# A change to a kernel

A Trainium2 kernel in Tile. Each change is traced through the code before it is run; then its result is given, and at the end why.

## The inputs

From the reference program:

~~~python
D_MODEL = 1024
BATCH = 1
SEQ = 1024
DEPTH = 2
CHUNK = 64
Q_BLOCK = 128
N_EVEN = (DEPTH + 1) // 2
N_ODD = DEPTH // 2
MLA_HEADS = 8
MLA_Q_LORA = 384
MLA_KV_LORA = 256
MLA_NOPE = 64
MLA_ROPE = 32
MLA_V = 64
SB_HEADS = 8
SB_HEAD_DIM = 64
SB_W = SB_HEADS * SB_HEAD_DIM
AB_WIDTH = MLA_HEADS * MLA_V + SB_W
AB_IN = MLA_Q_LORA + MLA_KV_LORA + MLA_ROPE + 3 * SB_W + AB_WIDTH
DIFF_HEADS = 8
DIFF_HEAD_DIM = 64
DIFF_QK = DIFF_HEADS * 2 * DIFF_HEAD_DIM
DIFF_WIDTH = DIFF_HEADS * 2 * DIFF_HEAD_DIM
DIFF_IN = 2 * DIFF_QK + 2 * DIFF_WIDTH
REL_BUCKETS = 32
REL_MAX_DIST = 128
ROPE_THETA = 10000.0
NORM_EPS = 1e-6
SUBLN_EPS = 1e-5
NEG_INF = -1e30
kernel_name = 'hybrid_mla_stickbreak_diffattn_encoder'
_drawn_inputs = setup_inputs
def setup_inputs(seed: int = 0) -> dict:
    key = jax.random.key(seed)
    ks = jax.random.split(key, 24)
    nrm = lambda k, shape, s: jax.random.normal(k, shape, jnp.float32) * s
    D = D_MODEL
    return {
        'x': nrm(ks[0], (BATCH, SEQ, D), 1.0),
        'c': nrm(ks[1], (BATCH, D), 1.0),
        'pos_offset': (jax.random.randint(ks[2], (BATCH,), 0, 64) * CHUNK).astype(jnp.int32),
        'rel_bias_table': nrm(ks[3], (REL_BUCKETS, DIFF_HEADS), 0.5),
        'ada_w': nrm(ks[4], (DEPTH, D, 3 * D), D ** -0.5),
        'ada_b': nrm(ks[5], (DEPTH, 3 * D), 0.01),
        'norm_g': 1.0 + nrm(ks[6], (DEPTH, D), 0.01),
        'final_g': 1.0 + nrm(ks[7], (D,), 0.01),
        'ab_w_in': nrm(ks[8], (N_EVEN, D, AB_IN), D ** -0.5),
        'ab_q_norm_g': 1.0 + nrm(ks[9], (N_EVEN, MLA_Q_LORA), 0.01),
        'ab_kv_norm_g': 1.0 + nrm(ks[10], (N_EVEN, MLA_KV_LORA), 0.01),
        'ab_w_uq': nrm(ks[11], (N_EVEN, MLA_Q_LORA, MLA_HEADS * (MLA_NOPE + MLA_ROPE)), MLA_Q_LORA ** -0.5),
        'ab_w_ukv': nrm(ks[12], (N_EVEN, MLA_KV_LORA, MLA_HEADS * (MLA_NOPE + MLA_V)), MLA_KV_LORA ** -0.5),
        'ab_w_out': nrm(ks[13], (N_EVEN, AB_WIDTH, D), AB_WIDTH ** -0.5),
        'dif_w_in': nrm(ks[14], (N_ODD, D, DIFF_IN), D ** -0.5),
        'dif_lam_q1': nrm(ks[15], (N_ODD, DIFF_HEAD_DIM), 0.1),
        'dif_lam_k1': nrm(ks[16], (N_ODD, DIFF_HEAD_DIM), 0.1),
        'dif_lam_q2': nrm(ks[17], (N_ODD, DIFF_HEAD_DIM), 0.1),
        'dif_lam_k2': nrm(ks[18], (N_ODD, DIFF_HEAD_DIM), 0.1),
        'dif_subln_g': 1.0 + nrm(ks[19], (N_ODD, 2 * DIFF_HEAD_DIM), 0.01),
        'dif_w_out': nrm(ks[20], (N_ODD, DIFF_WIDTH, D), DIFF_WIDTH ** -0.5),
    }
def setup_inputs(seed=0):
    import zlib
    import numpy as np
    out = dict(_drawn_inputs(seed))
    spreads = {}
    factors = {'ada_b': 4.59,
     'norm_g': 8.0,
     'final_g': 34.347,
     'ab_q_norm_g': 8.0,
     'ab_kv_norm_g': 8.0,
     'dif_lam_q1': 4.693,
     'dif_lam_k1': 6.304,
     'dif_lam_q2': 4.985,
     'dif_lam_k2': 8.0,
     'dif_subln_g': 64.0,
     'rel_bias_table': 3.043}
    for name, (base, spread) in spreads.items():
        noise = np.random.default_rng([zlib.crc32(name.encode()), seed]).standard_normal(out[name].shape)
        drawn = base * np.exp(spread * noise) if base else spread * noise
        out[name] = __import__('jax').numpy.asarray(drawn.astype(out[name].dtype))
    for name, factor in factors.items():
        out[name] = (out[name] * factor).astype(out[name].dtype)
    return out
~~~

## The kernel

This version passes the check below. Parts that the changes do not touch are left out, as marked.

~~~python
import math
from contextlib import ExitStack
import numpy as np
import concourse.bass as bass
import concourse.tile as tile
from concourse import mybir
from concourse.masks import make_identity
from concourse._compat import with_exitstack
F32 = mybir.dt.float32
F32R = mybir.dt.float32r
BF16 = mybir.dt.bfloat16
I32 = mybir.dt.int32
AF = mybir.ActivationFunctionType
ALU = mybir.AluOpType
AX = mybir.AxisListType
PSUM = bass.MemoryType.PSUM
DRAM = bass.MemoryType.DRAM
P = 128
D = 1024
S = 1024
KC = D // P
NT = S // P
NB_AB = 22
NEG = -1e30
ORDER = (4, 0, 5, 1, 6, 2, 7, 3)
LAM_INIT = 0.8 - 0.6 * math.exp(-0.3)
NREL = 1152
NZB = 4
VB0 = 2
EH = "pool"
EL = "pool"
N_FILL = (3, 3, 3, 3, 2, 2, 4, 4)
QB1 = 3
N_AHEAD = ((0, "vs", 1), (1, "zt", 2), (4, "w_st", 2), (5, "w_st", 2))
SC = "avavavvv"
LOK = lambda k, g: k in (0, 7)
WLO = ("vec", "pool")
PT1 = 3
ZB1 = 2
INV_FREQ = (
# ... lines 41 to 45 left out
BUCKET_STARTS = (
# ... lines 47 to 51 left out
def _two_pi_parts():
    rest = 2.0 * math.pi
    parts = []
    for _ in range(3):
        m, e = math.frexp(rest)
        part = math.ldexp(math.floor(m * 1024.0) / 1024.0, e)
        parts.append(part)
        rest -= part
    parts.append(rest)
    return parts
@with_exitstack
def kernel_body(ctx, tc, a, out):
    nc = tc.nc
    mm = nc.tensor.matmul
    def dma(dst, src):
        dst = dst.bitcast(F32) if dst.dtype == F32R else dst
        src = src.bitcast(F32) if src.dtype == F32R else src
        return nc.sync.dma_start(dst, src)
    const = ctx.enter_context(tc.tile_pool(name="const", bufs=1))
    wpool = ctx.enter_context(tc.tile_pool(name="wpool", bufs=2))
    rpool = ctx.enter_context(tc.tile_pool(name="rpool", bufs=16))
    dram = ctx.enter_context(tc.tile_pool(name="dram", bufs=1, space=DRAM))
    ps_s = ctx.enter_context(tc.tile_pool(name="ps_s", bufs=3, space=PSUM))
    ps_t = ctx.enter_context(tc.tile_pool(name="ps_t", bufs=2, space=PSUM))
    ps_v = ctx.enter_context(tc.tile_pool(name="ps_v", bufs=1, space=PSUM))
    ps_d = ctx.enter_context(tc.tile_pool(name="ps_d", bufs=2, space=PSUM))
    def res(name, dt=F32R):
        return rpool.tile([P, S], dt, name=name, tag="res")
    def s_bank():
        return ps_s.tile([P, 512], F32, name="sc", tag="sc")
    def t_bank():
        return ps_t.tile([P, 512], F32, name="tr", tag="tr")
    def v_bank():
        return ps_v.tile([P, 512], F32, name="pv", tag="pv")
    def d_bank():
        return ps_d.tile([P, 512], F32, name="psd", tag="psd")
    zs_d = dram.tile([4, P, S], F32, name="zs_d")
    yh_d = [dram.tile([8, P, S], F32, name=f"yh{i}_d") for i in range(2)]
    yl_d = [dram.tile([8, P, S], F32, name=f"yl{i}_d") for i in range(2)]
    cqh_d = dram.tile([3, P, S], F32, name="cqh_d")
    cql_d = dram.tile([3, P, S], F32, name="cql_d")
    ckh_d = dram.tile([2, P, S], F32, name="ckh_d")
    ckl_d = dram.tile([2, P, S], F32, name="ckl_d")
    tq_d = dram.tile([2, P, S], F32, name="tq_d")
    rq_d = dram.tile([NT, P], F32, name="rq_d")
    rkv_d = dram.tile([NT, P], F32, name="rkv_d")
    krot_d = dram.tile([P, S], F32, name="krot_d")
    xp_d = dram.tile([S, D], F32, name="xp_d")
    x1_d = dram.tile([S, D], F32, name="x1_d")
    rel_r = dram.tile([8, NREL], F32, name="rel_r")
    rel_d = dram.tile([8, 24, NREL], F32, name="rel_d")
    rin_d = dram.tile([8, NT, P], F32, name="rin_d")
    rst_d = dram.tile([8, NT, P], F32, name="rst_d")
    gate_d = dram.tile([2, D], F32, name="gate_d")
    smalls = const.tile([P, 82], F32, name="smalls")
# ... lines 107 to 109 left out
    identf = const.tile([P, P], F32, name="identf")
    make_identity(nc, identf)
    identb = const.tile([P, P], BF16, name="identb")
    make_identity(nc, identb)
    ones_sq = const.tile([P, P], F32, name="ones_sq")
    nc.gpsimd.memset(ones_sq, 1.0)
    ones = ones_sq[:, 0:1]
    mask_sb = const.tile([P, P], BF16, name="mask_sb")
# ... lines 118 to 120 left out
    mask_ch = const.tile([P, P], BF16, name="mask_ch")
    nc.gpsimd.memset(mask_ch, 0.0)
    nc.gpsimd.memset(mask_ch[0:64, 64:128], NEG)
    modc = [const.tile([P, 16], F32, name=f"modc{i}") for i in range(2)]
    gsc = [const.tile([P, 8], F32, name=f"gsc{i}") for i in range(2)]
    c_act = const.tile([P, 8], F32, name="c_act")
    neglam = const.tile([P, 1], F32, name="neglam")
    subgl = const.tile([P, 1], F32, name="subgl")
    def sub(eng, out_, x_, y_):
        return (nc.vector if eng == "vec" else nc.gpsimd).tensor_tensor(out_, x_, y_, op=ALU.subtract)
    def split(hi, lo, src, eng_hi="act", eng_lo="vec"):
        if eng_hi == "act":
            nc.scalar.copy(hi, src)
        else:
            (nc.vector if eng_hi == "vec" else nc.gpsimd).tensor_copy(hi, src)
        return sub(eng_lo, lo, src, hi.bitcast(F32))
    def wprep(src, n=1024, eng_hi="act", eng_lo="pool", alloc=None):
        st = wpool.tile([P, 1024], F32, name="w_st", tag="w_st")
        dma(st[:, :n], src)
        alloc = alloc or (lambda name: wpool.tile([P, 1024], F32R, name=name, tag=name))
        hi, lo = alloc("w_hi"), alloc("w_lo")
        split(hi[:, :n], lo[:, :n], st[:, :n], eng_hi, eng_lo)
        return hi[:, :n], lo[:, :n]
    def mm3(ps, sh, sl, mh, ml, start, stop):
        mm(ps, sh, mh, start=start, stop=False)
        mm(ps, sh, ml, start=False, stop=False)
        mm(ps, sl, mh, start=False, stop=stop)
    def dense_fm(w, rhs, evac, bank=None):
        wh, wl = (t.rearrange("p (k c) -> p k c", c=P) for t in w)
        nk = len(rhs)
        for half in range(2):
            ps = (bank or d_bank)()
            sl = slice(half * 512, half * 512 + 512)
            for k in range(nk):
                mm3(ps, wh[:, k, :], wl[:, k, :], rhs[k][0][:, sl], rhs[k][1][:, sl], k == 0, k == nk - 1)
            evac(ps, half, sl)
    def rstd_cols(pool, ss, n, scale, eps, name, extra=None):
        h, r, t = (pool.tile([P, n], F32, name=name + x, tag=name + x, bufs=2) for x in "hrt")
        if extra is None:
            nc.vector.tensor_scalar(h, ss, scale, eps, op0=ALU.mult, op1=ALU.add)
        else:
            nc.vector.scalar_tensor_tensor(t, extra, eps, extra, op0=ALU.mult, op1=ALU.mult)
            nc.vector.scalar_tensor_tensor(h, ss, scale, t, op0=ALU.mult, op1=ALU.add)
        ri = r.bitcast(I32)
        nc.vector.tensor_scalar(ri, h.bitcast(I32), 1, None, op0=ALU.logical_shift_right)
        nc.vector.tensor_scalar(ri, ri, -1, 0x5F3759DF, op0=ALU.mult, op1=ALU.add)
        nc.vector.tensor_scalar(h, h, -0.5, None, op0=ALU.mult)
        for _ in range(3):
            nc.vector.tensor_mul(t, r, r)
            nc.vector.tensor_mul(t, t, h)
            nc.vector.scalar_tensor_tensor(r, t, 1.5, r, op0=ALU.add, op1=ALU.mult)
        return r
    def row_out(pool, cols, n, dst, bank):
        tr = bank()
        nc.tensor.transpose(tr[0:n, 0:P], cols, identf)
        row = pool.tile([16, P], F32, name="row", tag="row", bufs=2)
        nc.vector.tensor_copy(row[0:n], tr[0:n, 0:P])
        dma(dst, row[0:n])
    def row_bc(src, n):
        o = src.rearrange("(o t) p -> o (t p)", o=1)
        if src.shape[0] == NT:
            return o.to_broadcast([n, S])
        return o.rearrange("o (b x) -> o b x", b=2).to_broadcast([n, 2, 256])
    def cols_bc(dg, cols, bank):
        ps = bank()
        for n in range(4):
            sl = slice(n * P, n * P + P)
            nc.vector.tensor_scalar(dg[:, sl], identf, cols[:, n:n + 1], None, op0=ALU.mult)
            mm(ps[:, sl], ones_sq, dg[:, sl], start=True, stop=True)
        return ps
    def row_sums(tile_of, nt, bank):
        ps = bank()
        for t in range(nt):
            mm(ps[:, t:t + 1], tile_of(t), ones, start=True, stop=True)
        return ps[:, 0:nt]
    def modulate(pool, hT, layer, k, sl, src, eng_hi, eng_lo):
        hf = pool.tile([P, 512], F32, name="hf", tag="hf", bufs=3)
        nc.scalar.activation(hf, src, AF.Identity, scale=gsc[layer][:, k:k + 1], bias=modc[layer][:, k:k + 1])
        return split(hT[k][0][:, sl], hT[k][1][:, sl], hf, eng_hi, eng_lo)
    def mod_finish(layer):
        nc.vector.tensor_scalar(gsc[layer], modc[layer][:, 8:16], 1.0, None, op0=ALU.add)
        nc.vector.tensor_mul(gsc[layer], gsc[layer], ng[:, layer * 8:layer * 8 + 8])
    def z_evac(z, func, scale):
        def evac(ps, half, sl):
            nc.scalar.activation(z[:, sl], ps, func, scale=scale)
            if func == AF.Sigmoid:
                nc.vector.tensor_mul(z[:, sl], z[:, sl], ps)
            else:
                nc.vector.scalar_tensor_tensor(z[:, sl], z[:, sl], 1.0, ps, op0=ALU.add, op1=ALU.mult)
        return evac
    def v_evac(vs, scale=None):
        def evac(ps, half, sl):
            if scale is None:
                nc.scalar.copy(vs[:, sl], ps)
            else:
                nc.vector.tensor_mul(vs[:, sl], ps, scale[:, sl])
        return evac
    def v_rows(vs, hi, lo, n):
        for g in range(2):
            tr = t_bank()
            for j in range(4):
                nc.tensor.transpose(tr[:, j * P:(j + 1) * P], vs[:, (4 * g + j) * P:(4 * g + j + 1) * P], identf)
            src = tr.rearrange("p (t e d) -> p t e d", t=4, e=n)
            nc.scalar.copy(hi(g), src)
            sub("vec", lo(g), src, hi(g).bitcast(F32))
    def v_pair(vs, vt):
        v_rows(vs, lambda g: vt[:, 4 * g:4 * g + 4, 0::3, :], lambda g: vt[:, 4 * g:4 * g + 4, 1:3, :], 2)
    def pieces(i):
        L = P * (i + 1)
        if i < 4:
            return [(0, L, max(256, L))]
        return [(0, 512, 512), (512, L - 512, max(256, L - 512))]
    def scores(i, pairs, mask):
        q = slice(i * P, i * P + P)
        got = []
        for lo_, n, nn in pieces(i):
            ps = s_bank()
            diag = mask is not None and lo_ <= i * P < lo_ + n
            for m, (st, mv) in enumerate(pairs):
                mm(ps[:, :nn], st[:, q], mv[:, lo_:lo_ + nn], start=m == 0, stop=not diag and m == len(pairs) - 1)
            if diag:
                mm(ps[:, i * P - lo_:i * P - lo_ + P], identb, mask, start=False, stop=True)
            got.append((ps[:, :n], slice(lo_, lo_ + n)))
        return got
    def transpose_chunk(c, pa, pb):
        tiles = []
        for j in range(c + 1):
            tr = t_bank()
            lo_ = 0 if j < c else P
            if j < c:
                nc.tensor.transpose(tr[:, 0:P], pa[:, (2 * j + 1) * P:(2 * j + 2) * P], identf)
            nc.tensor.transpose(tr[:, P:256], pb[:, (2 * j + 1) * P:(2 * j + 2) * P], identf)
            nc.tensor.transpose(tr[:, 256:384], pa[:, 2 * j * P:(2 * j + 1) * P], identf)
            nc.tensor.transpose(tr[:, 384:512], pb[:, 2 * j * P:(2 * j + 1) * P], identf)
            th = pools["pt"].tile([P, 512], F32R, name="pt_h", tag="pt_h")
            tl = pools["pt"].tile([P, 512], F32R, name="pt_l", tag="pt_l")
            if j == c:
                nc.gpsimd.memset(th[:, 0:P].bitcast(F32), 0.0)
                nc.gpsimd.memset(tl[:, 0:P].bitcast(F32), 0.0)
            split(th[:, lo_:], tl[:, lo_:], tr[:, lo_:], "act", "vec")
            tiles.append((th, tl))
        return tiles
    def pv_chunk(dst, tiles, passes):
        n = len(tiles)
        for j, tt in enumerate(tiles):
            for m in range(2):
                kb = 2 * j + 1 - m
                ps_ = passes(kb)
                for x, (st, w) in enumerate(ps_):
                    mm(dst, st, tt[w][:, m * 256:m * 256 + 256],
                       start=j == 0 and m == 0 and x == 0,
                       stop=j == n - 1 and m == 1 and x == len(ps_) - 1)
    def run_heads(weights_fn, passes, done, mid=None):
        pt = {}
        pv = None
        for idx, i in enumerate(ORDER):
            pt[i] = weights_fn(i)
            if mid is not None and idx in (3, 7):
                mid(idx // 4)
            if idx in (2, 3, 6, 7):
                c = i // 2
                b = 0 if c < 2 else 1
                if idx in (2, 6):
                    pv = v_bank()
                tiles = transpose_chunk(c, pt[2 * c], pt[2 * c + 1])
                pv_chunk(pv[:, b * 256:b * 256 + 256], tiles, passes)
                if idx in (3, 7):
                    done(pv, 0 if idx == 3 else 1)
    def w_tile(i):
        if i < 4:
            return pools["pw"].tile([P, 512], F32, name="f0", tag="f0", bufs=2)
        return pools["pw"].tile([P, 1024], F32, name="g0", tag="g0", bufs=3)
    def u_tile(i):
        if i < 4:
            return pools["pu"].tile([P, 514], F32, name="f1", tag="f1", bufs=2)
        return pools["pu"].tile([P, 1026], F32, name="g1", tag="g1", bufs=2)
    def qk_dense(w, hT, b_t, bank=None):
        a_t = pools["qk"].tile([P, S], F32R, name="qk_a", tag="qk_a")
        k_t = pools["qk"].tile([P, S], F32R, name="qk_k", tag="qk_k")
        def evac(ps, half, sl):
            split(a_t[:, sl], k_t[:, sl], ps, "act", "vec")
        dense_fm(w, hT, evac, bank)
        dma(b_t[0:64], k_t[0:64])
        dma(k_t[0:64], a_t[64:128])
        dma(a_t[64:128], a_t[0:64])
        return a_t, b_t, k_t
    def zero_lo(n, pool):
        ts = [pool.tile([P, S], F32R, name=f"qk_b{j}", tag=f"qk_b{j}", bufs=1) for j in range(n)]
        for t_ in ts:
            nc.gpsimd.memset(t_[64:128].bitcast(F32), 0.0)
        return ts
    def half_passes(vt, e):
        st = lambda kb: vt[:, kb, 2 * e:2 * e + 2, :].rearrange("p s d -> p (s d)")
        return lambda kb: [(st(kb), 0), (st(kb), 1)]
    def par_view(ap, par):
        return ap.rearrange("p (b c x) -> p c b x", b=2, c=2)[:, par]
    def halves(ap):
        return ap.rearrange("p (b x) -> p b x", b=2)
    def col(i):
        return (i // 2) % 2 * 4 + i // 4 * 2 + i % 2
    def put_y(layer, blk, par, y, keep, pool, tag_h, tag_l, bufs):
        if keep is not None:
            split(halves(keep[par][0]), halves(keep[par][1]), y, "act", "vec")
            return
        yh = pool.tile([P, 512], F32R, name="yh", tag=tag_h, bufs=bufs)
        yl = pool.tile([P, 512], F32R, name="yl", tag=tag_l, bufs=bufs)
        split(halves(yh), halves(yl), y, "act", "pool")
        dma(par_view(yh_d[layer][blk], par), halves(yh))
        dma(par_view(yl_d[layer][blk], par), halves(yl))
    def keep_y():
        return [(pools["qk"].tile([P, S], F32R, name="y_h", tag="qk_a")[:, :512],
                 pools["qk"].tile([P, S], F32R, name="y_l", tag="qk_k")[:, :512]) for _ in range(2)]
    def finish_half(pool, pv, par, e, ot):
        mine = slice(0, 64) if e == 0 else slice(64, 128)
        other = slice(64, 128) if e == 0 else slice(0, 64)
        cp = pool.tile([P, 512], F32, name="cp", tag="cp", bufs=1)
        nc.scalar.copy(cp[mine], pv[other])
        nc.vector.tensor_tensor(par_view(ot, par)[mine], halves(pv)[mine], halves(cp)[mine], op=ALU.add)
    def load_wo(layer, half, f2s, alloc, gate, eng):
        wo = {}
        for f2 in f2s:
            st = wpool.tile([P, 1024], F32, name="w_st", tag="w_st")
            dma(st, a[f"wo{layer}"][half, f2])
            st2 = st.rearrange("p (x c) -> p x c", x=2)
            for x in range(2):
                eng.tensor_tensor(st2[:, x], st2[:, x], gate, op=ALU.mult)
            hi = alloc(f"wo{layer}{half}h{f2}")
            lo = alloc(f"wo{layer}{half}l{f2}")
            split(hi, lo, st, "act", "pool")
            for x in range(2):
                wo[2 * f2 + x] = (hi[:, x * 512:x * 512 + 512], lo[:, x * 512:x * 512 + 512])
        return wo
    def load_y(layer, t, f0, n, pool=None):
        yt = []
        for src, nm in ((yh_d[layer], "hi"), (yl_d[layer], "lo")):
            if pool is None:
                y_ = wpool.tile([P, 1024], F32R, name="w_" + nm, tag="w_" + nm)
            else:
                y_ = pool.tile([P, 4 * P], F32R, name="y_" + nm, tag="y_" + nm, bufs=2)
            y_ = y_.rearrange("p (f c) -> p f c", c=P)[:, :n, :]
            dma(y_, src[f0:f0 + n, :, t * P:t * P + P].rearrange("f p c -> p f c"))
            yt.append(y_)
        return {f0 + j: (yt[0][:, j, :], yt[1][:, j, :]) for j in range(n)}
    def rows_of(y2, t, f):
        o = col(t) % 4 * P
        return {f: tuple(y_[:, o:o + P] for y_ in y2[col(t) // 4])}
    def cycle_bank():
        cyc[0] += 1
        return (s_bank, s_bank, s_bank, d_bank, d_bank)[cyc[0] % 5]()
    def out_half(ys, wo, fs, x_, xr, bank):
        ps = bank()
        for n, f in enumerate(fs):
            mm3(ps, ys[f][0], ys[f][1], wo[f][0], wo[f][1], n == 0, n == len(fs) - 1)
        nc.vector.tensor_tensor(x_, ps, xr, op=ALU.add)
    def load_gate(pool, layer, half):
        g = pool.tile([P, 512], F32, name="gate", tag="gate", bufs=1)
        dma(g, gate_d[layer:layer + 1, half * 512:half * 512 + 512].to_broadcast([P, 512]))
        return g
    def ada_sweep(pool, src, acc):
        for kk in range(KC):
            st = pool.tile([P, 2048], F32, name="ada_st", tag="ld", bufs=NLD)
            src(st, slice(kk * P, (kk + 1) * P))
            for q in range(4):
                s_, a_ = (t[:, q * 512:q * 512 + 512] for t in (st, acc))
                if kk == 0:
                    nc.vector.tensor_scalar(a_, s_, c_act[:, 0:1], None, op0=ALU.mult)
                else:
                    nc.vector.scalar_tensor_tensor(a_, s_, c_act[:, kk:kk + 1], a_, op0=ALU.mult, op1=ALU.add)
            yield kk
    def ada_cols(dst, bias, acc):
        ps = t_bank()
        for n in range(16):
            mm(ps[:, n:n + 1], acc[:, n * P:n * P + P], ones, start=True, stop=True)
        nc.vector.tensor_tensor(dst.rearrange("p (i n) -> p i n", n=8), ps[:, 0:16].rearrange("p (i n) -> p i n", n=8), bias, op=ALU.add)
    pools = {}
    cyc = [0]
    NLD = 6
    X_TAGS = [("lsq0", 1), ("lsq1", 1), ("lsq2", 1), ("zb", 2), ("zb", 2), ("lat_h", 2), ("lat_h", 2), ("lat_l", 2)]
    hT = [(res(f"h0h{k}"), res(f"h0l{k}")) for k in range(KC)]
    with tc.tile_pool(name="a0", bufs=1, reuse_waits="tile") as a0:
        sgc = a0.tile([P, 8], F32, name="sgc")
# ... lines 402 to 404 left out
        def ada_load(k):
            ada_st[k] = a0.tile([P, KC, 256], F32, name="ada_st", tag="ld", bufs=NLD)
            dma(ada_st[k].rearrange("p r c -> p (r c)"), a["ada_k"][k])
            return ada_st[k]
        xts = []
        junka = a0.tile([P, 2, D], F32, name="junka", tag="acc")
        for g in range(2):
            ss = a0.tile([P, 4], F32, name="ss", tag="ss", bufs=2)
            for j in range(4):
                t = 4 * g + j
                tag, bufs = X_TAGS[t]
                xt = a0.tile([P, D], F32, name="xt", tag=tag, bufs=bufs)
                dma(xt, a["x"][t * P:t * P + P, :])
                if j % 2:
                    junk = a0.tile([P, D], F32, name="junk", tag="junk")
# ... lines 420 to 433 left out
        def ada_block(k):
            st = ada_st[k] if k in ada_st else ada_load(k)
            ac = a0.tile([P, 256], F32, name="ack", tag="ack", bufs=2)
# ... lines 437 to 453 left out
        w3 = a0.tile([P, 2, 1024], F32R, name="w3", tag="acc")
# ... lines 455 to 464 left out
        w4 = a0.tile([P, 2, 1024], F32R, name="w4", tag="ld", bufs=NLD)
        wk = [wprep(a["w0"][19], alloc=lambda name: w4[:, 0 if name == "w_hi" else 1, :])]
        tab = a0.tile([32, 8], F32, name="tab")
        dma(tab, a["tab"])
        rows = a0.tile([8, NREL], F32, name="rows", tag="junk")
        for s3 in range(3):
            cl = slice(s3 * 384, s3 * 384 + 384)
            oh = a0.tile([32, 512], F32, name="oh", tag="hf", bufs=3)
# ... lines 473 to 477 left out
        def ada_rest():
            def src(st, r):
                dma(st[:, 0:1024], a["ada_w"][0, r, 2048:3072])
                dma(st[:, 1024:2048], a["ada_w"][1, r, 2048:3072])
            bias = adab.rearrange("p (i n) -> p i n", n=8)
            for n in range(2):
                acc = a0.tile([P, 2048], F32, name="acc", tag="acc")
                yield from ada_sweep(a0, src if n == 0 else lambda st, r: dma(st, a["ada_w"][1, r, 0:2048]), acc)
                if n == 0:
                    gt = a0.tile([P, 16], F32, name="gt")
# ... lines 488 to 492 left out
        def more(n):
            with tc.issue_after(ready.ins), tc.issue_after(behind.ins):
                for _ in range(n):
                    next(rest, None)
        def latent(nblk, w_first, gain, hi_d, lo_d, row_d, banks=None):
            tags = [("lsq0", 1), ("lsq1", 1), ("lsq2", 1)] if banks else [("zb", 2)] * 2
            sq = [a0.tile([P, S], F32, name="lsq", tag=tag, bufs=bufs) for tag, bufs in tags]
            for b in range(nblk):
                lh = a0.tile([P, S], F32R, name="lat_h", tag="lat_h", bufs=2)
                ll = a0.tile([P, S], F32R, name="lat_l", tag="lat_l", bufs=2)
                def evac(ps, half, sl):
                    nc.scalar.activation(sq[b][:, sl], ps, AF.Square)
                    nc.scalar.activation(lh[:, sl], ps, AF.Copy, scale=gain[:, b:b + 1])
                    nc.vector.scalar_tensor_tensor(ll[:, sl], ps, gain[:, b:b + 1], lh[:, sl].bitcast(F32),
                                                   op0=ALU.mult, op1=ALU.subtract)
# ... lines 508 to 520 left out
        krt = a0.tile([P, S], F32, name="krt", tag="lat_h", bufs=2)
        def kr_evac(ps, half, sl):
            nc.vector.tensor_mul(krt[:, sl], ps, cs[:, sl])
        behind = latent(3, 16, qg, cqh_d, cql_d, rq_d, first)
        with tc.issue_after(ready.ins):
            pos_i = a0.tile([P, 1], I32, name="pos_i")
            dma(pos_i, a["pos"].to_broadcast([P, 1]))
            pos_f = a0.tile([P, 1], F32, name="pos_f")
            nc.vector.tensor_copy(pos_f, pos_i)
            ar = a0.tile([P, S], F32, name="ar", tag="ld", bufs=NLD)
            dma(ar, a["arange"].to_broadcast([P, S]))
            cs = a0.tile([P, S], F32, name="cs", tag="cs")
            nred = a0.tile([P, S], F32, name="nred", tag="junk")
# ... lines 534 to 542 left out
            lamt = a0.tile([P, 4, 64], F32, name="lamt", tag="ld", bufs=NLD)
            dma(lamt.rearrange("p n d -> p (n d)"), a["lam"].to_broadcast([P, 256]))
            lj = a0.tile([P, 2, 64], F32, name="lj")
            nc.vector.tensor_mul(lj, lamt[:, 0::2, :], lamt[:, 1::2, :])
            le = a0.tile([P, 2], F32, name="le")
# ... lines 548 to 552 left out
        rqb = a0.tile([P, S], F32, name="rqb", tag="lsq2", bufs=1)
# ... lines 554 to 556 left out
        te = a0.tile([P, S], F32, name="te", tag="lsq0")
# ... lines 558 to 560 left out
        to = a0.tile([P, S], F32, name="to", tag="lsq1")
# ... lines 562 to 566 left out
        krc = a0.tile([P, S], F32, name="krc", tag="lat_l", bufs=2)
# ... lines 568 to 575 left out
        for b in range(NZB):
            z = a0.tile([P, S], F32, name="zb", tag="zb", bufs=2)
# ... lines 578 to 583 left out
    enter = lambda st, name, bufs, side="left": st.enter_context(
        tc.tile_pool(name=name, bufs=bufs, side=side, reuse_waits="tile"))
# ... lines 586 to 590 left out
    yp = enter(atb, "yp0", 2)
    mp = enter(atb, "mp", 1)
# ... lines 593 to 595 left out
    def v_tiles():
        vs = yp.tile([P, S], F32, name="vs", tag="vs", bufs=1)
        vt = yp.tile([P, NT, 4, 64], F32R, name="vt", tag="vt", bufs=VB0)
        return vs, vt
    qb = zero_lo(2, zp)
    for pr in range(4):
        ot = yp.tile([P, S], F32, name="ot", tag="ot", bufs=1)
        vs, vt = v_tiles()
# ... lines 604 to 606 left out
        zt = zp.tile([P, S], F32, name="zt", tag="zt")
        for e in range(2):
            a_t, b_t, k_t = qk[e]
            def sb_weights(i):
                L = P * (i + 1)
                u, w = u_tile(i), w_tile(i)
                nc.gpsimd.memset(u[:, L:L + 1], 1.0)
                for ps, sl in scores(i, [(a_t, k_t), (b_t, k_t)], mask_sb):
                    nc.scalar.activation(u[:, sl], ps, AF.Sigmoid, scale=-0.125)
                    nc.scalar.activation(w[:, sl], ps, AF.Sigmoid, scale=0.125)
                ur = u[:, 0:L][:, ::-1]
                nc.vector.tensor_tensor_scan(ur, ur, ur, 1.0, op0=ALU.mult, op1=ALU.bypass)
                nc.vector.tensor_mul(w[:, :L], w[:, :L], u[:, 1:L + 1])
                return w
            run_heads(sb_weights, half_passes(vt, e), lambda pv, par: finish_half(yp, pv, par, e, ot))
            if e == 0:
                qk.append(qk_dense(wprep(a["w0"][2 * pr + 1]), hT, qb[1]))
                dense_fm(wprep(a["w0"][8 + pr]), hT, z_evac(zt, AF.Sigmoid, 1.0))
        if pr < 4 - NZB:
            zm = zp.tile([P, S], F32, name="zt", tag="zt")
            dense_fm(wprep(a["w0"][12 + NZB + pr]), hT, z_evac(zm, AF.Sigmoid, 1.0))
            dma(zs_d[NZB + pr], zm)
        nc.gpsimd.tensor_mul(ot, ot, zt)
        for par in range(2):
            put_y(0, 4 + pr, par, par_view(ot, par), None, yp, "yh", "yl", 1)
    sbp.close()
    mla = ExitStack()
# ... lines 634 to 641 left out
    rkv = mp.tile([P, S], F32, name="rkv")
    dma(rkv, row_bc(rkv_d, P))
    for b in range(3):
        cq.append((res(f"cqh{b}"), res(f"cql{b}")))
# ... lines 646 to 650 left out
    kst = [(res(f"ksh{e}"), res(f"ksl{e}")) for e in range(2)]
    rr = (slice(64, 128), slice(0, 64))
    nr = (slice(0, 64), slice(64, 128))
    for half in range(2):
        sl = slice(half * 512, half * 512 + 512)
        kr_t = mp.tile([P, 512], F32, name="kr_t", tag="mq_f", bufs=2)
        dma(kr_t, krot_d[:, sl])
        for e in range(2):
            split(kst[e][0][rr[e], sl], kst[e][1][rr[e], sl], kr_t[rr[e]], "act", "pool")
    wo_alloc = lambda n: wop.tile([P, S], F32R, name=n, tag="wo")
    def rows_part(half, wo, fs, src):
        sl = slice(half * 512, half * 512 + 512)
        for t in range(NT):
            ys = load_y(0, t, fs[0], len(fs), mf)
            xr = mf.tile([P, 512], F32, name="xr", tag="xr", bufs=1)
            dma(xr, src[t * P:t * P + P, sl])
            out_half(ys, wo, fs, xr, xr, d_bank)
            dma(xp_d[t * P:t * P + P, sl], xr)
            yield
    def fill():
        for half in range(2):
            yield from rows_part(half, load_wo(0, half, (2, 3), wo_alloc, load_gate(mf, 0, half), nc.gpsimd), (4, 5, 6, 7), a["x"])
        yield from rows_part(0, wo_a, (0, 1, 2), xp_d)
    filler = fill()
    y_last = None
    def mla_prep(h):
        pr, e = divmod(h, 2)
        qh_ = qkp.tile([P, S], F32R, name="mq_h", tag="qk_a")
        ql_ = qkp.tile([P, S], F32R, name="mq_l", tag="qk_k")
        def q_evac(ps, half, sl):
            qt = mp.tile([P, 512], F32, name="mq_f", tag="mq_f", bufs=2)
            nc.vector.tensor_mul(qt, ps, tq[e][:, sl])
            split(qh_[:, sl], ql_[:, sl], qt, "act", "pool")
        def kn_evac(ps, half, sl):
            knp = mp.tile([P, 512], F32, name="kn_f", tag="mq_f", bufs=2)
            nc.vector.tensor_mul(knp, ps, rkv[:, sl])
            for e_ in range(2):
                split(kst[e_][0][nr[e_], sl], kst[e_][1][nr[e_], sl], knp[nr[e_]], "act", "pool")
        if e == 0:
            pair["wq"] = wprep(a["wuq"][pr], 768, EH, EL)
        dense_fm([w[:, e * 384:e * 384 + 384] for w in pair["wq"]], cq, q_evac)
        if e == 0:
            pair["ot"] = yp.tile([P, S], F32, name="ot", tag="ot", bufs=1)
            vs, pair["vt"] = v_tiles()
            wkv = wprep(a["wukv"][pr], 512, EH, EL)
            dense_fm([w[:, 0:256] for w in wkv], ck, v_evac(vs, rkv))
            dense_fm([w[:, 256:512] for w in wkv], ck, kn_evac)
            v_pair(vs, pair["vt"])
            pair["zt"] = mf.tile([P, S], F32, name="zt", tag="zt", bufs=1)
            dma(pair["zt"], zs_d[pr])
        return qh_, ql_
    pair = {}
    prep = mla_prep(0)
    for h in range(8):
        pr, e = divmod(h, 2)
        qh_, ql_ = prep
        vt, ot, zt = pair["vt"], pair["ot"], pair["zt"]
        if h == 6:
            wo_a = load_wo(0, 0, (0, 1), res, load_gate(mf, 0, 0), nc.gpsimd)
        if h == 7:
            y_last = keep_y()
        kh_, kl_ = kst[e]
        lst = mp.tile([P, NT], F32, name="lst", tag="lst", bufs=2)
        lst2 = mp.tile([P, 4], F32, name="lst2", tag="lst2", bufs=2)
        def mla_weights(i):
            w = w_tile(i)
            st = mp.tile([P, 3], F32, name="st", tag="st", bufs=4)
            got = scores(i, [(qh_, kh_), (qh_, kl_), (ql_, kh_)], mask_ch)
            for n, (ps, sl) in enumerate(got):
                nc.vector.reduce_max(st[:, n:n + 1], ps, axis=AX.X)
            if i < 4:
                nc.vector.tensor_scalar(st[:, 2:3], st[:, 0:1], -mscale, None, op0=ALU.mult)
            else:
                nc.vector.tensor_scalar(st[:, 2:3], st[:, 0:1], st[:, 1:2], -mscale, op0=ALU.max, op1=ALU.mult)
            c1, c2 = col(i), col(i) // 4 * 2 + i % 2
            for n, (ps, sl) in enumerate(got):
                nc.scalar.activation(w[:, sl], ps, AF.Exp, scale=mscale, bias=st[:, 2:3],
                                     accum_out=lst[:, c1:c1 + 1] if n == 0 else lst2[:, c2:c2 + 1])
            return w
        def mla_mid(par):
            c1 = slice(4 * par, 4 * par + 4)
            rl = mp.tile([P, 4], F32, name="rl", tag="rl", bufs=2)
            nc.vector.tensor_tensor(lst[:, 4 * par + 2:4 * par + 4], lst[:, 4 * par + 2:4 * par + 4],
                                    lst2[:, 2 * par:2 * par + 2], op=ALU.add)
            nc.vector.reciprocal(rl, lst[:, c1])
            row_out(mp, rl, 4, rin_d[h, c1], t_bank)
            rb = mp.tile([P, 512], F32, name="rb", tag="rb", bufs=1)
            dma(halves(rb)[nr[e]], row_bc(rin_d[h, c1], 64))
            z_ = par_view(zt, par)
            nc.gpsimd.tensor_tensor(z_[nr[e]], halves(rb)[nr[e]], z_[nr[e]], op=ALU.mult)
        def mla_done(pv, par):
            finish_half(yp, pv, par, e, ot)
            if e == 1:
                z_, o_ = par_view(zt, par), par_view(ot, par)
                nc.vector.tensor_tensor(o_, o_, z_, op=ALU.mult)
                put_y(0, pr, par, o_, y_last, yp, "yh", "yl", 1)
        run_heads(mla_weights, half_passes(vt, e), mla_done, mla_mid)
        if h < 7:
            prep = mla_prep(h + 1)
        for _ in range(N_FILL[h]):
            next(filler)
    next(filler, None)
    wo_b = load_wo(0, 1, (0, 1), wo_alloc, load_gate(mf, 0, 1), nc.gpsimd)
    hT = [(res(f"h1h{k}"), res(f"h1l{k}")) for k in range(KC)]
    mla.close()
    atb.close()
    with tc.tile_pool(name="c0", bufs=1, reuse_waits="tile") as c0:
        xr_of = lambda: c0.tile([P, D], F32, name="xr", tag="xr", bufs=2)
        junk = c0.tile([P, D], F32, name="junk")
        xr2 = [xr_of() for _ in range(2)]
        xs = {t: c0.tile([P, D], F32, name=f"x1_{t}") for t in (0, 1, 4, 5, 2, 3, 6, 7)}
        ssq = [c0.tile([P, 4], F32, name=f"ss{g}") for g in range(2)]
        for t in (0, 1, 4, 5, 2, 3, 6, 7):
            ys = load_y(0, t, 0, 3)
            ys.update(rows_of(y_last, t, 3))
            if t < 2:
                xr = wpool.tile([P, 1024], F32, name="w_st", tag="w_st")
            elif t in (4, 5):
                xr = xr2[t - 4]
            else:
                xr = xr_of()
            dma(xr, xp_d[t * P:t * P + P, :])
            for wo, fs, sl in ((wo_b, (0, 1, 2, 3), slice(512, 1024)), (wo_a, (3,), slice(0, 512))):
                out_half(ys, wo, fs, xs[t][:, sl], xr[:, sl], cycle_bank)
            dma(x1_d[t * P:t * P + P, :], xs[t])
            nc.scalar.activation(junk, xs[t], AF.Square, accum_out=ssq[t // 4][:, t % 4:t % 4 + 1])
            if t not in (3, 7):
                continue
            g = t // 4
            rs = rstd_cols(c0, ssq[g], 4, 1.0 / D, 1e-6, "rd")
            for j in range(4):
                nc.vector.tensor_scalar(xs[4 * g + j], xs[4 * g + j], rs[:, j:j + 1], None, op0=ALU.mult)
            for k in range(KC):
                tr = t_bank()
                for j in range(4):
                    nc.tensor.transpose(tr[:, j * P:(j + 1) * P], xs[4 * g + j][:, k * P:(k + 1) * P], identf)
                modulate(c0, hT, 1, k, slice(g * 512, g * 512 + 512), tr, "vec", "pool" if k % 2 else "vec")
# ... lines 788 to 794 left out
    pools["pt"] = enter(db, "pt1", PT1)
    yp = enter(db, "yp1", 1)
    qb = zero_lo(QB1, qkp)
    nq = 0
    for h in range(8):
        bank = s_bank if h == 0 else d_bank
        comps = []
        for c in range(2):
            comps.append(qk_dense(wprep(a["w1"][2 * h + c]), hT, qb[nq % QB1], bank))
            nq += 1
            if c == 0:
                vs = yp.tile([P, S], F32, name="vs", tag="vs")
                dense_fm(wprep(a["wv1"][h]), hT, v_evac(vs), bank)
                zt = yp.tile([P, S], F32, name="zt", tag="zt", bufs=ZB1)
                dense_fm(wprep(a["w1"][16 + h]), hT, z_evac(zt, AF.Tanh, 0.5), bank)
        v_t = yp.tile([P, NT, 2, 128], F32R, name="v_t", tag="v_t")
        v_rows(vs, lambda g: v_t[:, 4 * g:4 * g + 4, 0:1, :], lambda g: v_t[:, 4 * g:4 * g + 4, 1:2, :], 1)
        tz = yp.tile([P, S], F32, name="tz", tag="tz")
        rel = rel_d[h]
        dma(tz, bass.AP(tensor=rel.tensor, offset=rel.offset + 127, ap=[[NREL - 16, 8], [NREL - 1, 16], [1, S]]))
        nc.gpsimd.memset(tz[0:64, 960:1024], NEG)
        lst = yp.tile([P, NT], F32, name="lst", tag="lst", bufs=2)
        lst2 = yp.tile([P, 4], F32, name="lst2", tag="lst2", bufs=2)
        fin = []
        def diff_weights(i):
            L = P * (i + 1)
            st = yp.tile([P, 10], F32, name="st", tag="st", bufs=4)
# ... lines 822 to 840 left out
        rb = yp.tile([P, S], F32, name="rb", tag="rb")
# ... lines 842 to 859 left out
        def diff_done(pv, par):
            ov = yp.tile([P, 512], F32, name="ov", tag="ov", bufs=2)
            nc.scalar.copy(ov, pv)
            sq = yp.tile([P, 512], F32, name="sq", tag="sq", bufs=2)
            nc.scalar.activation(sq, ov, AF.Square)
            z_ = par_view(zt, par)
            nc.vector.scalar_tensor_tensor(z_, halves(ov), subgl, z_, op0=ALU.mult, op1=ALU.mult)
            fin.append(sq)
            if par == 1 and h < 7:
                diff_finish((0, 1))
# ... lines 870 to 872 left out
    wo = [load_wo(1, half, range(4), res, load_gate(yp, 1, half), nc.vector) for half in range(2)]
    order = (0, 1, 4, 5, 2, 3, 6, 7)
    ahead = {}
    for t, tag, bufs in N_AHEAD:
        ys = load_y(1, t, 0, 6)
        xa = ahead[t] = (wpool if tag == "w_st" else yp).tile([P, D], F32, name="xa", tag=tag, bufs=bufs)
# ... lines 879 to 883 left out
    with tc.tile_pool(name="e0", bufs=1, reuse_waits="tile") as e0:
        fg = e0.tile([P, D], F32, name="fg")
        dma(fg, a["final_g"].to_broadcast([P, D]))
        for t in order:
# ... lines 888 to 892 left out
            else:
                xr = wpool.tile([P, 1024], F32, name="w_st", tag="w_st")
                dma(xr, x1_d[t * P:t * P + P, :])
            xn = e0.tile([P, D], F32, name="xn", tag="xn", bufs=3)
# ... lines 897 to 899 left out
            junk = e0.tile([P, D], F32, name="junk", tag="junk", bufs=1)
            ss = e0.tile([P, 1], F32, name="ss", tag="ss", bufs=2)
# ... lines 902 to 908 left out
    def blk(w):
        k = w.shape[0] // P
        return w.reshape(k, P, w.shape[1]).transpose(1, 0, 2).reshape(P, -1)
    def wo_blk(w):
        return w.reshape(4, 2, P, 2, 512).transpose(3, 0, 2, 1, 4).reshape(2, 4, P, 1024)
    def cols(v):
        return v.reshape(-1, P).T
    w = f["ab_w_in"][0]
    cq, ckv, kr, qs, ks, vs, z = np.split(w, [384, 640, 672, 1184, 1696, 2208], axis=1)
# ... lines 918 to 944 left out
    for (s, b), (e, _) in zip(starts[:-1], starts[1:]):
# ... lines 946 to 966 left out
def kernel(**inputs):
# ... lines 968 to 972 left out
    for name, arr in arrays.items():
        aps[name] = nc.dram_tensor(f"in_{name}_dram", arr.shape, mybir.dt.from_np(arr.dtype), kind="ExternalInput").ap()
    out = nc.dram_tensor("out_0_dram", (S, D), F32, kind="ExternalOutput").ap()
# ... lines 976 to 980 left out
~~~

## The check

Each version is built for the chip and then run in the instruction-level simulator with its race detector on. The run must end, and the outputs must be finite and agree with the reference within bounds. A version can fail by a data race, a semaphore race, a deadlock, NaN or inf, wrong values, a read of memory that it has not written, or a refusal by the build. The simulator fills memory that was never written with NaN and refuses most reads of bytes that still belong to an earlier tile. Tile gives a tile its slot at its first write; tiles of one tag take their slots in the order in which the code first writes them, while other ready work may be reordered; a deadlock over slots is found when the kernel is built.

## Change 1, to the kernel above

~~~diff
--- before.py
+++ after.py
@@ -23,6 +23,7 @@
 NB_AB = 22
 NEG = -1e30
 ORDER = (4, 0, 5, 1, 6, 2, 7, 3)
+ORDER_SEQ = (0, 2, 1, 3, 4, 6, 5, 7)
 LAM_INIT = 0.8 - 0.6 * math.exp(-0.3)
 NREL = 1152
 NZB = 4
@@ -154,8 +155,8 @@
             for k in range(nk):
                 mm3(ps, wh[:, k, :], wl[:, k, :], rhs[k][0][:, sl], rhs[k][1][:, sl], k == 0, k == nk - 1)
             evac(ps, half, sl)
-    def rstd_cols(pool, ss, n, scale, eps, name, extra=None):
-        h, r, t = (pool.tile([P, n], F32, name=name + x, tag=name + x, bufs=2) for x in "hrt")
+    def rstd_cols(pool, ss, n, scale, eps, name, extra=None, bufs=2):
+        h, r, t = (pool.tile([P, n], F32, name=name + x, tag=name + x, bufs=bufs) for x in "hrt")
         if extra is None:
             nc.vector.tensor_scalar(h, ss, scale, eps, op0=ALU.mult, op1=ALU.add)
         else:
@@ -193,8 +194,8 @@
         for t in range(nt):
             mm(ps[:, t:t + 1], tile_of(t), ones, start=True, stop=True)
         return ps[:, 0:nt]
-    def modulate(pool, hT, layer, k, sl, src, eng_hi, eng_lo):
-        hf = pool.tile([P, 512], F32, name="hf", tag="hf", bufs=3)
+    def modulate(pool, hT, layer, k, sl, src, eng_hi, eng_lo, tag="hf", bufs=3):
+        hf = pool.tile([P, 512], F32, name="hf", tag=tag, bufs=bufs)
         nc.scalar.activation(hf, src, AF.Identity, scale=gsc[layer][:, k:k + 1], bias=modc[layer][:, k:k + 1])
         return split(hT[k][0][:, sl], hT[k][1][:, sl], hf, eng_hi, eng_lo)
     def mod_finish(layer):
@@ -270,16 +271,16 @@
                     mm(dst, st, tt[w][:, m * 256:m * 256 + 256],
                        start=j == 0 and m == 0 and x == 0,
                        stop=j == n - 1 and m == 1 and x == len(ps_) - 1)
-    def run_heads(weights_fn, passes, done, mid=None):
+    def run_heads(weights_fn, passes, done, mid=None, seq=False):
         pt = {}
         pv = None
-        for idx, i in enumerate(ORDER):
+        for idx, i in enumerate(ORDER_SEQ if seq else ORDER):
             pt[i] = weights_fn(i)
             if mid is not None and idx in (3, 7):
                 mid(idx // 4)
             if idx in (2, 3, 6, 7):
                 c = i // 2
-                b = 0 if c < 2 else 1
+                b = c % 2 if seq else c // 2
                 if idx in (2, 6):
                     pv = v_bank()
                 tiles = transpose_chunk(c, pt[2 * c], pt[2 * c + 1])
@@ -312,12 +313,14 @@
     def half_passes(vt, e):
         st = lambda kb: vt[:, kb, 2 * e:2 * e + 2, :].rearrange("p s d -> p (s d)")
         return lambda kb: [(st(kb), 0), (st(kb), 1)]
-    def par_view(ap, par):
+    def par_view(ap, par, seq=False):
+        if seq:
+            return halves(ap[:, 512 * par:512 * par + 512])
         return ap.rearrange("p (b c x) -> p c b x", b=2, c=2)[:, par]
     def halves(ap):
         return ap.rearrange("p (b x) -> p b x", b=2)
-    def col(i):
-        return (i // 2) % 2 * 4 + i // 4 * 2 + i % 2
+    def col(i, seq=False):
+        return i if seq else (i // 2) % 2 * 4 + i // 4 * 2 + i % 2
     def put_y(layer, blk, par, y, keep, pool, tag_h, tag_l, bufs):
         if keep is not None:
             split(halves(keep[par][0]), halves(keep[par][1]), y, "act", "vec")
@@ -330,12 +333,12 @@
     def keep_y():
         return [(pools["qk"].tile([P, S], F32R, name="y_h", tag="qk_a")[:, :512],
                  pools["qk"].tile([P, S], F32R, name="y_l", tag="qk_k")[:, :512]) for _ in range(2)]
-    def finish_half(pool, pv, par, e, ot):
+    def finish_half(pool, pv, par, e, ot, seq=False):
         mine = slice(0, 64) if e == 0 else slice(64, 128)
         other = slice(64, 128) if e == 0 else slice(0, 64)
         cp = pool.tile([P, 512], F32, name="cp", tag="cp", bufs=1)
         nc.scalar.copy(cp[mine], pv[other])
-        nc.vector.tensor_tensor(par_view(ot, par)[mine], halves(pv)[mine], halves(cp)[mine], op=ALU.add)
+        nc.vector.tensor_tensor(par_view(ot, par, seq)[mine], halves(pv)[mine], halves(cp)[mine], op=ALU.add)
     def load_wo(layer, half, f2s, alloc, gate, eng):
         wo = {}
         for f2 in f2s:
@@ -361,9 +364,9 @@
             dma(y_, src[f0:f0 + n, :, t * P:t * P + P].rearrange("f p c -> p f c"))
             yt.append(y_)
         return {f0 + j: (yt[0][:, j, :], yt[1][:, j, :]) for j in range(n)}
-    def rows_of(y2, t, f):
-        o = col(t) % 4 * P
-        return {f: tuple(y_[:, o:o + P] for y_ in y2[col(t) // 4])}
+    def rows_of(y2, t, f, seq=False):
+        o = col(t, seq) % 4 * P
+        return {f: tuple(y_[:, o:o + P] for y_ in y2[col(t, seq) // 4])}
     def cycle_bank():
         cyc[0] += 1
         return (s_bank, s_bank, s_bank, d_bank, d_bank)[cyc[0] % 5]()
@@ -639,7 +642,7 @@
         ck.append((res(f"ckh{b}"), res(f"ckl{b}")))
         dma(ck[b][0], ckh_d[b])
         dma(ck[b][1], ckl_d[b])
-    rkv = mp.tile([P, S], F32, name="rkv")
+    rkv = mp.tile([P, S], F32, name="rkv", tag="rkv")
     dma(rkv, row_bc(rkv_d, P))
     for b in range(3):
         cq.append((res(f"cqh{b}"), res(f"cql{b}")))
@@ -710,6 +713,7 @@
         if h == 7:
             y_last = keep_y()
         kh_, kl_ = kst[e]
+        seq = h == 7
         lst = mp.tile([P, NT], F32, name="lst", tag="lst", bufs=2)
         lst2 = mp.tile([P, 4], F32, name="lst2", tag="lst2", bufs=2)
         def mla_weights(i):
@@ -722,7 +726,8 @@
                 nc.vector.tensor_scalar(st[:, 2:3], st[:, 0:1], -mscale, None, op0=ALU.mult)
             else:
                 nc.vector.tensor_scalar(st[:, 2:3], st[:, 0:1], st[:, 1:2], -mscale, op0=ALU.max, op1=ALU.mult)
-            c1, c2 = col(i), col(i) // 4 * 2 + i % 2
+            c1 = col(i, seq)
+            c2 = i - 4 if seq else c1 // 4 * 2 + i % 2
             for n, (ps, sl) in enumerate(got):
                 nc.scalar.activation(w[:, sl], ps, AF.Exp, scale=mscale, bias=st[:, 2:3],
                                      accum_out=lst[:, c1:c1 + 1] if n == 0 else lst2[:, c2:c2 + 1])
@@ -730,21 +735,24 @@
         def mla_mid(par):
             c1 = slice(4 * par, 4 * par + 4)
             rl = mp.tile([P, 4], F32, name="rl", tag="rl", bufs=2)
-            nc.vector.tensor_tensor(lst[:, 4 * par + 2:4 * par + 4], lst[:, 4 * par + 2:4 * par + 4],
-                                    lst2[:, 2 * par:2 * par + 2], op=ALU.add)
+            if not seq:
+                nc.vector.tensor_tensor(lst[:, 4 * par + 2:4 * par + 4], lst[:, 4 * par + 2:4 * par + 4],
+                                        lst2[:, 2 * par:2 * par + 2], op=ALU.add)
+            elif par == 1:
+                nc.vector.tensor_tensor(lst[:, 4:8], lst[:, 4:8], lst2, op=ALU.add)
             nc.vector.reciprocal(rl, lst[:, c1])
             row_out(mp, rl, 4, rin_d[h, c1], t_bank)
             rb = mp.tile([P, 512], F32, name="rb", tag="rb", bufs=1)
             dma(halves(rb)[nr[e]], row_bc(rin_d[h, c1], 64))
-            z_ = par_view(zt, par)
+            z_ = par_view(zt, par, seq)
             nc.gpsimd.tensor_tensor(z_[nr[e]], halves(rb)[nr[e]], z_[nr[e]], op=ALU.mult)
         def mla_done(pv, par):
-            finish_half(yp, pv, par, e, ot)
+            finish_half(yp, pv, par, e, ot, seq)
             if e == 1:
-                z_, o_ = par_view(zt, par), par_view(ot, par)
+                z_, o_ = par_view(zt, par, seq), par_view(ot, par, seq)
                 nc.vector.tensor_tensor(o_, o_, z_, op=ALU.mult)
                 put_y(0, pr, par, o_, y_last, yp, "yh", "yl", 1)
-        run_heads(mla_weights, half_passes(vt, e), mla_done, mla_mid)
+        run_heads(mla_weights, half_passes(vt, e), mla_done, mla_mid, seq)
         if h < 7:
             prep = mla_prep(h + 1)
         for _ in range(N_FILL[h]):
@@ -752,39 +760,46 @@
     next(filler, None)
     wo_b = load_wo(0, 1, (0, 1), wo_alloc, load_gate(mf, 0, 1), nc.gpsimd)
     hT = [(res(f"h1h{k}"), res(f"h1l{k}")) for k in range(KC)]
+    xs = {}
+    ssq = [mp.tile([P, 4], F32, name=f"ss{g}") for g in range(2)]
+    def e_row(t, junk, bank):
+        ys = load_y(0, t, 0, 3)
+        ys.update(rows_of(y_last, t, 3, True))
+        dma(xs[t], xp_d[t * P:t * P + P, :])
+        for wo, fs, sl in ((wo_b, (0, 1, 2, 3), slice(512, 1024)), (wo_a, (3,), slice(0, 512))):
+            out_half(ys, wo, fs, xs[t][:, sl], xs[t][:, sl], bank)
+        dma(x1_d[t * P:t * P + P, :], xs[t])
+        nc.scalar.activation(junk, xs[t], AF.Square, accum_out=ssq[t // 4][:, t % 4:t % 4 + 1])
+    def e_norm(g, pool):
+        rs = rstd_cols(pool, ssq[g], 4, 1.0 / D, 1e-6, "rd", bufs=1)
+        for j in range(4):
+            nc.vector.tensor_scalar(xs[4 * g + j], xs[4 * g + j], rs[:, j:j + 1], None, op0=ALU.mult)
+    def e_mod(g, ks, bank, *hf):
+        for k in ks:
+            tr = bank()
+            for j in range(4):
+                nc.tensor.transpose(tr[:, j * P:(j + 1) * P], xs[4 * g + j][:, k * P:(k + 1) * P], identf)
+            modulate(hf[0], hT, 1, k, slice(g * 512, g * 512 + 512), tr, "vec", "pool" if k % 2 else "vec", *hf[1:])
+    xs[0] = yp.tile([P, D], F32, name="x1_0", tag="vs", bufs=1)
+    xv = yp.tile([P, 2, D], F32, name="x1_v", tag="vt", bufs=VB0)
+    xs[1], xs[2] = xv[:, 0, :], xv[:, 1, :]
+    xs[3] = mp.tile([P, D], F32, name="x1_3", tag="rkv")
+    junk = wpool.tile([P, 1024], F32, name="junk", tag="w_st")
+    for t in range(4):
+        e_row(t, junk, d_bank)
+    e_norm(0, mp)
+    e_mod(0, range(6), d_bank, mp, "mq_f", 2)
     mla.close()
     atb.close()
     with tc.tile_pool(name="c0", bufs=1, reuse_waits="tile") as c0:
-        xr_of = lambda: c0.tile([P, D], F32, name="xr", tag="xr", bufs=2)
         junk = c0.tile([P, D], F32, name="junk")
-        xr2 = [xr_of() for _ in range(2)]
-        xs = {t: c0.tile([P, D], F32, name=f"x1_{t}") for t in (0, 1, 4, 5, 2, 3, 6, 7)}
-        ssq = [c0.tile([P, 4], F32, name=f"ss{g}") for g in range(2)]
-        for t in (0, 1, 4, 5, 2, 3, 6, 7):
-            ys = load_y(0, t, 0, 3)
-            ys.update(rows_of(y_last, t, 3))
-            if t < 2:
-                xr = wpool.tile([P, 1024], F32, name="w_st", tag="w_st")
-            elif t in (4, 5):
-                xr = xr2[t - 4]
-            else:
-                xr = xr_of()
-            dma(xr, xp_d[t * P:t * P + P, :])
-            for wo, fs, sl in ((wo_b, (0, 1, 2, 3), slice(512, 1024)), (wo_a, (3,), slice(0, 512))):
-                out_half(ys, wo, fs, xs[t][:, sl], xr[:, sl], cycle_bank)
-            dma(x1_d[t * P:t * P + P, :], xs[t])
-            nc.scalar.activation(junk, xs[t], AF.Square, accum_out=ssq[t // 4][:, t % 4:t % 4 + 1])
-            if t not in (3, 7):
-                continue
-            g = t // 4
-            rs = rstd_cols(c0, ssq[g], 4, 1.0 / D, 1e-6, "rd")
-            for j in range(4):
-                nc.vector.tensor_scalar(xs[4 * g + j], xs[4 * g + j], rs[:, j:j + 1], None, op0=ALU.mult)
-            for k in range(KC):
-                tr = t_bank()
-                for j in range(4):
-                    nc.tensor.transpose(tr[:, j * P:(j + 1) * P], xs[4 * g + j][:, k * P:(k + 1) * P], identf)
-                modulate(c0, hT, 1, k, slice(g * 512, g * 512 + 512), tr, "vec", "pool" if k % 2 else "vec")
+        for t in range(4, 8):
+            xs[t] = c0.tile([P, D], F32, name=f"x1_{t}")
+        for t in range(4, 8):
+            e_row(t, junk, cycle_bank)
+        e_norm(1, c0)
+        e_mod(0, (6, 7), t_bank, c0)
+        e_mod(1, range(KC), t_bank, c0)
     at0.close()
     at1 = ExitStack()
     pools["qk"] = enter(at1, "qk1", QB1, "right")
~~~

### Trace

**1. The diff, hunk by hunk.**
- `ORDER_SEQ = (0, 2, 1, 3, 4, 6, 5, 7)` is added.
- `rstd_cols` gains `bufs`; `modulate` gains `tag` and `bufs`.
- `run_heads`, `par_view`, `col`, `finish_half`, `rows_of` gain `seq`; this touches `b`, the `pv` bank halves and the `f0`/`g0` tags.
- `rkv` gets the explicit tag `"rkv"`.
- `seq = h == 7`; `c1`, `c2`, `mla_mid`, `mla_done` follow it (`lst`, `lst2`, `zt`, `ot`).
- `ssq` moves from `c0` to `mp`; `e_row`, `e_norm`, `e_mod` are new.
- Rows 0 to 3 run before `mla.close()`, with `xs` in tags `vs`, `vt`, `rkv`, `junk` in `w_st`, `hf` in `mq_f`, PSUM from `d_bank`.
- Inside `c0`: rows 4 to 7, `e_norm(1, c0)`, `e_mod(0, (6, 7), ...)`, `e_mod(1, ...)`.

**2. `run_heads` with `seq`: are the chunks right?** The body runs `c = i // 2` at idx 2, 3, 6, 7.
- idx 2: i=1, c=0, b=0, needs `pt[0]`, `pt[1]`; both exist.
- idx 3: i=3, c=1, b=1, needs `pt[2]`, `pt[3]`; `done(pv, 0)` covers queries 0 to 511.
- idx 6: i=5, c=2, b=0; idx 7: i=7, c=3, b=1; `done(pv, 1)` covers 512 to 1023.

`par_view(ap, par, True)` is `ap[:, 512 * par:512 * par + 512]`, which matches. Without `seq`, `c // 2` equals the old `0 if c < 2 else 1` for c = 0..3.

**3. Do the weight tiles fit their slots in the new order?** `w_tile` gives `tag="f0", bufs=2` for i < 4 and `tag="g0", bufs=3` otherwise. `mla_weights` first writes `w` by `nc.scalar.activation(w[:, sl], ps, AF.Exp, ...)`. The readers of `w` are the transposes in `transpose_chunk(c, pt[2 * c], pt[2 * c + 1])`, which read `pa` and `pb`.

The old order 4, 0, 5, 1, 6, 2, 7, 3, for `f0`:
- w0 takes slot A, w1 takes slot B.
- At idx 3, chunk 0 reads w0 and w1 and frees both.
- w2 (idx 5) and w3 (idx 7) take them again. At most two are live.

The new order at h = 7, for `f0`:
- idx 0: w0 takes a slot (A), once head 6's w2 is released by its chunk 1.
- idx 1: w2 takes slot B. Its readers are in chunk 1, at idx 3.
- idx 2: w1 needs a slot. Both are held.

Can A free? Chunk 0 has only j = 0 = c, so its instructions are `transpose(tr[:, P:256], pb[:, 128:256])`, then `transpose(tr[:, 256:384], pa[:, 0:128])`, then `transpose(tr[:, 384:512], pb[:, 0:128])`, with pa = w0 and pb = w1. w0 has exactly one reader, the middle transpose. By columns it needs neither w1 nor the first transpose. All three write one tile `tr`, one PSUM bank.
- If the second write to `tr` is ordered behind the first, then w0's release waits on the first transpose, that waits on w1, and w1 waits on w0's release. That is a cycle.
- If it can be moved ahead, A frees and w1 is written. Chunk 0 then completes, and w3 takes w1's slot while w2 holds B.

Tile keeps two TensorE instructions on one bank of one tile in queue order, which gives the first case. The exact edge lies in the builder and is not printed.

Can B free instead? w2's readers in chunk 1 are, at j=0, `transpose(tr[:, 0:P], pa[:, 128:256])` and `tr[:, 256:384]`, and at j=1 `tr[:, 256:384]` from `pa[:, 256:384]`. These `tr` tiles have tag `"tr"` and are first written after chunk 0's `tr`, in code order. At j=1 the first write reads pb = w3, which is written after w1 in tag order. B does not free before w1. The only way out is the reordering on chunk 0's `tr`.

**4. The same count for `g0`.** Order 4, 6, 5, 7 with three slots: w4, w6, w5 are live at idx 6. Chunk 2 frees w4 and w5, and w7 takes one. Three slots suffice.

**5. `lst` and `lst2` columns.** With `seq`, `c1 = i`. For i < 4 `pieces` gives one piece, so n=1 never occurs and the negative `c2` is unused. For i = 4..7, `c2` = 0..3. `mla_mid(0)` runs at idx 3 and reads `lst[:, 0:4]`, written by i = 0, 2, 1, 3. `mla_mid(1)` adds all four `lst2` columns to `lst[:, 4:8]`. The row order of `rin_d[h, c1]` is then sequential like `z_`.

**6. Heads 6 and 7 share `ot` and `zt`.** Head 6 (e=0) fills partitions 0:64 through the interleaved view, for both `par`, at true query columns. Head 7 fills 64:128 through the sequential view, also at true columns. `o_ * z_` over columns 0:512 finds both partition halves written. `y_last[par]` is sequential, and `rows_of(y_last, t, 3, True)` takes `y2[t // 4]` at offset `t % 4 * 128`: t=5 gives `y2[1]`, 128. The values agree.

**7. `e_row` before the close.**
- `xs[0]` takes `vs` (4096 B) after `v_pair` of h=6.
- `xv` is 8192 B, equal to `vt` (8·4·64·4); with `VB0 = 2` one slot holds pair 3's `vt` and the other is free.
- `xs[3]` takes `rkv` after its last read in `mla_prep(6)`.
- `dma(xs[t], xp_d[...])` writes every byte before `out_half` adds in place, with one PSUM input on VectorE.
- `junk` is first written after `wo_b`'s two `w_st` stagings, and is written only.
- `wo_a[3]` is read until row 7 and holds `res` slots. `e_mod(0, range(6))` writes 12 `hT` tiles, and 12 + 4 `wo_a` tiles make the 16 slots. k = 6, 7 come after all `e_row` calls in code order.

**8. Tiles used after their pools close.** `mp` and `yp` are entered in `atb` (`mp = enter(atb, "mp", 1)`). After `atb.close()`:
- `e_row(4..7)` writes `ssq[1]`, and `e_norm(1, c0)` reads it; it belongs to `mp`.
- `e_mod(0, (6, 7), ...)` reads `xs[0..3]`, which belong to `yp` and `mp`.

The old code kept all of these in `c0`. `c0` opens after the close and may be placed on those bytes: its `junk` and `x1_4..7` are written before the transposes of `xs[0..3]` in code order. Whether the builder refuses the use of a released tile, or what such a read then finds, is open. The Trainium skill does not say how a closed pool's tile is treated. `y_last` and `wo_b` were read in `c0` before the change too; their pools are created in lines left out.

**9. Weighing.** One fault stands, and one use is in doubt. The slot cycle on `f0` at h = 7 (w0, w2 live, w1 waiting, `bufs=2`) is found when the kernel is built and does not depend on timing; it rests on the writes to `tr` keeping code order. The use of `ssq[1]` and `xs[0..3]` after `atb.close()` would show earlier only if the builder refuses it while tracing. The forecast is a deadlock at build, with a refusal and a stale-tile read as the next most likely.

Verdict before the run: it deadlocks (chance of passing: 5 in 100).

### Result

The version deadlocked.

~~~text
DeadlockException: Deadlock detected!
Tile f0_7562 (needed by I-7571, InstActivation from kernel.py::732) is waiting for a slot of tag 'f0' (without tag= or offset=, a tile's tag is its name) of pool 'pw0' (bufs=2); all of that tag's slots are held by f0_7542, f0_7552.
Tile sc_7646 (needed by I-7647, InstMatmult from kernel.py::241) is waiting for a slot of tag 'sc' (without tag= or offset=, a tile's tag is its name) of pool 'ps_s' (bufs=3); all of that tag's slots are held by sc_7564, sc_7589, sc_7642.
Tile w_hi_8005 (needed by I-8006, InstDMACopy from kernel.py::70) is waiting for a slot of tag 'w_hi' (without tag= or offset=, a tile's tag is its name) of pool 'wpool' (bufs=2); all of that tag's slots are held by w_hi_7953, w_hi_7979.
Tile w_lo_8007 (needed by I-8008, InstDMACopy from kernel.py::70) is waiting for a slot of tag 'w_lo' (without tag= or offset=, a tile's tag is its name) of pool 'wpool' (bufs=2); all of that tag's slots are held by w_lo_7955, w_lo_7981.
If the tiles on a line above must be live at the same time, raise bufs= for their tag or give some of them another tag.
  line 991, in kernel: with tile.TileContext(nc, schedule_with_timeline_sim=True) as tc:
~~~

## Trying a fix

Step 3's cycle: at kernel.py::732 `f0_7562` is w1, while `f0_7542` and `f0_7552`, w0 and w2, fill both slots. Each `seq` chunk must directly follow its own pair, without a third buffer. Step 8's closed-pool uses of `ssq[1]` and `xs[0..3]` are taken out too.

~~~diff
--- before.py
+++ after.py
@@ -24,5 +24,5 @@
 NEG = -1e30
 ORDER = (4, 0, 5, 1, 6, 2, 7, 3)
-ORDER_SEQ = (0, 2, 1, 3, 4, 6, 5, 7)
+ORDER_SEQ = (0, 1, 2, 3, 4, 5, 6, 7)
 LAM_INIT = 0.8 - 0.6 * math.exp(-0.3)
 NREL = 1152
@@ -279,8 +279,8 @@
             if mid is not None and idx in (3, 7):
                 mid(idx // 4)
-            if idx in (2, 3, 6, 7):
+            if idx in ((1, 3, 5, 7) if seq else (2, 3, 6, 7)):
                 c = i // 2
                 b = c % 2 if seq else c // 2
-                if idx in (2, 6):
+                if idx in ((1, 5) if seq else (2, 6)):
                     pv = v_bank()
                 tiles = transpose_chunk(c, pt[2 * c], pt[2 * c + 1])
@@ -762,5 +762,5 @@
     hT = [(res(f"h1h{k}"), res(f"h1l{k}")) for k in range(KC)]
     xs = {}
-    ssq = [mp.tile([P, 4], F32, name=f"ss{g}") for g in range(2)]
+    ssq = [mp.tile([P, 4], F32, name="ss0")]
     def e_row(t, junk, bank):
         ys = load_y(0, t, 0, 3)
@@ -790,8 +790,10 @@
     e_norm(0, mp)
     e_mod(0, range(6), d_bank, mp, "mq_f", 2)
+    e_mod(0, (6, 7), d_bank, wpool, "w_st", 2)
     mla.close()
     atb.close()
     with tc.tile_pool(name="c0", bufs=1, reuse_waits="tile") as c0:
         junk = c0.tile([P, D], F32, name="junk")
+        ssq.append(c0.tile([P, 4], F32, name="ss1"))
         for t in range(4, 8):
             xs[t] = c0.tile([P, D], F32, name=f"x1_{t}")
@@ -799,5 +801,4 @@
             e_row(t, junk, cycle_bank)
         e_norm(1, c0)
-        e_mod(0, (6, 7), t_bank, c0)
         e_mod(1, range(KC), t_bank, c0)
     at0.close()
~~~

Chunk 0 now reads w0 and w1 before w2 asks for a slot, so two `f0` slots suffice. All reads of `xs[0..3]` precede the close; blocks 6 and 7 wait in `w_st`, and only their splits wait for `wo_a[3]`'s `res` slots, which row 7 frees without needing them. The new risk is that this deferred split, or the left-out pool layout, hides another slot cycle. Chance of passing: 72 in 100.

The patched version passed the check.

The patched version passes the check (it was not run on a chip), so two `f0` slots suffice. The patch cures the fault but no longer places block 2 ahead of chunk 0 in the code, nor block 6 ahead of chunk 2, which the three `g0` slots of step 4 allowed. "must directly follow" is too strong: by the rule below, block 1 need only come before block 2 in the tag's order, since chunk 0's reads then need no tile that waits for their slots. "only their splits wait": block 6's fit the freed `f2 = 0` pair. A third `f0` buffer was another place; it was not tried, and the lines that would show whether there is room for it are left out. The order, `ssq` and `w_st` hunks were not tested alone.

## Why change 1 failed

The rule comes from the code and the message: tiles of a tag that are live together cannot exceed `bufs`, and the read that would free a slot must not depend on the tile that waits for it. Before the change `ORDER` protected the same `w_tile` line: chunk 0, at idx 3, reads blocks 0 and 1 before block 2 is written at idx 5.

On a chip. The build stops while the instructions are being ordered, so no program exists and nothing reaches a chip.

The trace in hindsight. Step 3 decided it. Its open doubt, whether block 0's one transpose can move ahead of the first write to `tr`, rested on builder behaviour that is not printed; the message settles that no slot was freed. Step 7 overcounts: only the two `wo_a` tiles of `f2 = 1` are read until row 7, and the pair of `f2 = 0` is last read in `fill`, so 14 of the 16 `res` slots are needed there, not 16. Step 8 read the pools of `ssq` and `xs[0..3]` from printed lines but left open how closed pools are treated, and step 9 counted it as a doubt. The deadlock was raised by the scheduling, which follows the tracing of the kernel, so no refusal came while tracing; what would have come after the scheduling was not seen. The patched version moves `ssq[1]` into `c0` and all reads of `xs[0..3]` ahead of the `close()` calls, so its pass does not test the rest of step 8.

To carry over. When a change reorders the producers of a loop whose tiles share a tag, count the tiles of that tag that are written but not yet read for the last time at each trip against `bufs`. Check whether the reader that would free a slot sits behind an instruction that needs the waiting tile.
